# A change to a kernel

A Trainium2 kernel in raw Bass. Each change is traced through the code before it is run; then its result is given, and at the end why.

## The inputs

From the reference program:

~~~python
D_MODEL = 1024
BATCH = 1
SEQ = 512
DEPTH = 2
CHUNK = 64
N_MIXERS = 2
HEAD_SIZE = 64
N_HEADS = D_MODEL // HEAD_SIZE
D_FF = 4 * D_MODEL
CONV_WIDTH = 3
D_DECAY_LORA = 64
D_AAA_LORA = 64
D_MV_LORA = 32
D_GATE_LORA = 160
N_CONV_LAYERS = (DEPTH + 1) // 2
N_RWKV_LAYERS = DEPTH // 2
N_VRES = max(N_RWKV_LAYERS - 1, 0)
N_MOD = 6
NORM_EPS = 1e-6
GN_EPS = 64e-5
N_A_LAYERS = DEPTH // 2
N_B_LAYERS = DEPTH - N_A_LAYERS
GDN_HEADS = 8
GDN_DK = 128
GDN_DV = 128
GDN_KDIM = GDN_HEADS * GDN_DK
GDN_VDIM = GDN_HEADS * GDN_DV
QKV_DIM = 2 * GDN_KDIM + GDN_VDIM
GDN_PROJ_DIM = QKV_DIM + GDN_VDIM + 2 * GDN_HEADS
CONV_WIDTH_2 = 4
SB_HEADS = 8
SB_DH = D_MODEL // SB_HEADS
SB_DIM = SB_HEADS * SB_DH
Q_BLOCK = 128
D_FF_2 = -(-8 * D_MODEL // (3 * 256)) * 256
EPS = 1e-6
_drawn_inputs = setup_inputs
def setup_inputs(seed=0):
    out = dict(first_inputs(seed))
    for name, value in second_inputs(seed + 1).items():
        if name != "x":
            out[name + "_2"] = value
    return out
def setup_inputs(seed=0):
    import zlib
    import numpy as np
    out = dict(_drawn_inputs(seed))
    spreads = {}
    factors = {'rw_w1': 8.0,
     'rw_w2': 8.0,
     'rw_a0': 7.363,
     'rw_a1': 7.137,
     'rw_a2': 7.176,
     'rw_k_k': 2.97,
     'rw_ln_w': 7.011,
     'rw_ln_b': 8.0,
     'attn_norm_2': 5.245,
     'ffn_norm_2': 5.213,
     'gdn_o_gain_2': 8.0,
     'kv_norm_2': 24.507,
     'k_gain_2': 24.186,
     'sb_q_gain_2': 23.656}
    for name, (base, spread) in spreads.items():
        noise = np.random.default_rng([zlib.crc32(name.encode()), seed]).standard_normal(out[name].shape)
        drawn = base * np.exp(spread * noise) if base else spread * noise
        out[name] = __import__('jax').numpy.asarray(drawn.astype(out[name].dtype))
    for name, factor in factors.items():
        out[name] = (out[name] * factor).astype(out[name].dtype)
    return out
~~~

## The kernel

This version passes the check below. Parts that the changes do not touch are left out, as marked.

~~~python
from contextlib import ExitStack
import numpy as np
import concourse.bass as bass
from concourse import mybir
from concourse.alu_op_type import AluOpType as ALU
F32 = mybir.dt.float32
F32R = mybir.dt.float32r
ACT = mybir.ActivationFunctionType
SCRATCH = 4096
P = 128
T = 512
KT = 8
D = 1024
COLS = {}
def _cols():
    at = 0
    for name, n in [("c", 8), ("norm_g", 32), ("final_g", 8), ("ada_b", 96), ("conv_w", 24), ("mu", 48),
# ... lines 18 to 20 left out
        COLS[name] = (at, n)
        at += n
# ... lines 23 to 29 stand in the diff
    parts = []
    def put(name, a):
        TAB[name] = (sum(x.shape[1] for x in parts), a.shape[1])
        parts.append(np.ascontiguousarray(np.broadcast_to(a, (P, a.shape[1])), dtype=np.float32))
    put("ones", np.ones((P, P)))
    put("ident", (i == j))
    put("bones", (i // 64 == j // 64))
    put("tri", (i >= j))
    put("sup", (i < j))
# ... lines 39 to 45 stand in the diff
        put(f"lw{n}", (r // (2 * m) == j // (2 * m)) & (r % (2 * m) >= m) & (j % (2 * m) < m))
    put("up", (r // 2 == j // 2) & (r < j))
    put("gwm", np.concatenate([(r <= j), -1.0 * (r < j)], axis=1))
    return np.concatenate(parts, axis=1)
NTAB = tables().shape[1]
NSCAN = NTAB - NMAIN
STREAM = {
# ... lines 53 to 90 left out
        self.handle, self.n, self.value, self.final = handle, 0, {}, False
    def up(self, *step):
        self.n += 1
        if not self.final and step in self.value:
            raise ValueError(f"{self.handle.name} {step} counted twice")
        if self.final and self.value.get(step) != self.n:
            raise ValueError(f"{self.handle.name} {step} counted otherwise")
        self.value[step] = self.n
        return self.handle, 1
    def at(self, *step):
        return self.handle, (self.value[step] if self.final else 1)
# ... lines 102 to 105 left out
    def use(self, key, tally, *step, hold=False):
        while self.n % len(self.tiles) in self.held:
            self.n += 1
        i = self.n % len(self.tiles)
        self.n += 1
        if hold:
            self.held.add(i)
        if key in self.turn:
            raise ValueError(f"{key} planned twice")
        self.turn[key] = (i, self.last[i], tally)
        self.last[i] = (tally, step)
    def let_go(self, key):
        self.held.discard(self.turn[key][0])
    def tile(self, key):
        return self.tiles[self.turn[key][0]]
    def free(self, key):
        _, last, tally = self.turn[key]
        return last[0].at(*last[1]) if last else (tally.handle, 0)
class Nothing:
    def then_inc(self, sem, n):
        return self
# ... lines 127 to 133 left out
    def wait_ge(self, sem, value):
        pass
# ... lines 136 to 138 left out
    def wait_ge(self, sem, value):
        if self.reached.get(sem.name, 0) < value:
            self.reached[sem.name] = value
            self.e.wait_ge(sem, value)
# ... lines 143 to 149 left out
        self.activation, self.table = e.activation, e.preload_act_table_set
# ... lines 151 to 160 left out
def build(nc, x, cols, tab, w, lo2, out):
    ctx = ExitStack()
    with ctx:
        at = [SCRATCH + 128]
# ... lines 165 to 170 left out
        X = place("X", [P, KT, T], F32)
        hh_at = at[0]
        HH = place("HH", [P, KT, T], F32R)
        HL = place("HL", [P, KT, T], F32R)
# ... lines 175 to 182 left out
        CC = place("CC", [P, NCOL], F32)
        TB = place("TB", [P, NMAIN], F32)
        MOD = place("MOD", [P, 96], F32)
        ADA = place("ADA", [P, 2, 512], F32)
        EX = place("EX", [P, 512], F32)
        RST = place("RST", [P, T], F32)
        ACC = place("ACC", [P, T], F32)
        TMP = place("TMP", [P, 2, T], F32)
        SM = place("SM", [P, 64], F32)
# ... lines 192 to 195 left out
        CV = place("CV", [P, 2, T], F32, ar_at + 32768 + 16384 + 8192)
        def col(name, i=0):
# ... lines 198 to 204 stand in the diff
        def tb(name, rows=slice(0, P)):
            a, n = TAB[name]
            return TB[rows, a:a + n]
# ... lines 208 to 210 left out
        PS = [ctx.enter_context(nc.psum_tensor(f"ps{i}", [P, 512], F32)) for i in range(8)]
        def semaphore(name):
            return ctx.enter_context(nc.semaphore(name))
        s_x, s_cols, s_tab = semaphore("s_x"), semaphore("s_cols"), semaphore("s_tab")
# ... lines 215 to 218 left out
        def tally(name):
            tallies.append(Tally(semaphore(name)))
            return tallies[-1]
        mm, mod_mm, norm_mm = tally("dense_summed"), tally("mod_summed"), tally("norm_summed")
        scan_mm, gdn_mm, att_mm = tally("scan_summed"), tally("gdn_summed"), tally("att_summed")
        hi, half, out_act = tally("weight_high"), tally("input_high"), tally("out_activated")
        norm_act, square = tally("norm_activated"), tally("squared")
        scan_act, gdn_act, att_act = tally("scan_activated"), tally("gdn_activated"), tally("att_activated")
        lo, ada, mod = tally("weight_low"), tally("ada_weighted"), tally("mod_ready")
        norm_vec, out_vec, res = tally("norm_vector"), tally("out_vector"), tally("residual_added")
        scan_vec, gdn_vec, att_vec = tally("scan_vector"), tally("gdn_vector"), tally("att_vector")
        sumsq, scan_pool, gdn_pool = tally("squares_added"), tally("scan_pool"), tally("gdn_pool")
# ... lines 231 to 237 left out
        J = {"conv_in": runs("cin", 0, 12), "conv_out": runs("cout", 0, 4), "r": runs("rkv", 0, 4),
             "k": runs("rkv", 4, 4), "v": runs("rkv", 8, 4), "wo": runs("wo", 0, 4), "ab": runs("gab", 0, 1),
             "gout": runs("gout", 0, 4), "kk": runs("kv", 0, 4), "vv": runs("kv", 4, 4), "qq": runs("sq", 0, 4),
             "so": runs("so", 0, 4), "lora": runs("lwa", 0, 1) + runs("lg", 0, 1)}
# ... lines 242 to 279 left out
        big, sml, tmp = Ring(PS[0:4]), Ring(PS[4:8]), Ring([TMP[:, 0, :], TMP[:, 1, :]])
# ... lines 281 to 323 left out
        def halves(j):
            _, kt, c = shape(j)
# ... lines 326 to 360 left out
        def vector_gain(e, tag, g0, layer, which, s):
            a = 48 * layer + 8 * which
            g = COLS["norm_g"][0] + g0
            e.wait_ge(s_cols, 16)
            e.wait_ge(*mod.at(a // 4))
            e.wait_ge(*mod.at(a // 4 + 1))
            e.scalar_tensor_tensor(out=SM[:, s:s + 8], in0=MOD[:, a:a + 8], scalar=1.0, in1=CC[:, g:g + 8],
                                   op0=ALU.add, op1=ALU.mult).then_inc(*norm_vec.up(tag, "gain"))
# ... lines 369 to 395 stand in the diff
            e.activation(into, ps, ACT.Ln, scale=scale, bias=eps_col(eps)[0:n]).then_inc(*step.up(*key, "ln"))
            e.wait_ge(*step.at(*key, "ln"))
            e.activation(into, into, ACT.Exp, scale=-0.5).then_inc(*step.up(*key, "exp"))
            e.wait_ge(*step.at(*key, "exp"))
            e.activation(also, into, ACT.Square).then_inc(*step.up(*key, "sq"))
        def vector_rsqrt(e, into, also, ps, scale, eps, step, *key):
            e.scalar_tensor_tensor(out=also, in0=ps, scalar=eps / scale, in1=also, op0=ALU.add,
                                   op1=ALU.mult).then_inc(*step.up(*key, "r"))
            e.wait_ge(*step.at(*key, "r"))
# ... lines 405 to 419 stand in the diff
                tmp.use(("split", tag, k), norm_vec, tag, "lo", k)
        def vector_split(e, tag, gcol, bcol, of=None, ks=range(KT)):
            def low(k):
                e.wait_ge(*half.at(tag, k))
                t = tmp.tile(("split", tag, k))
                if bcol:
                    e.scalar_tensor_tensor(out=HL[:, k, :], in0=t, scalar=bcol(k), in1=HH[:, k, :].bitcast(F32),
                                           op0=ALU.add, op1=ALU.subtract).then_inc(*norm_vec.up(tag, "lo", k))
                else:
                    e.tensor_tensor(HL[:, k, :], t, HH[:, k, :].bitcast(F32),
                                    ALU.subtract).then_inc(*norm_vec.up(tag, "lo", k))
            e.wait_ge(s_cols, 16)
            e.wait_ge(*norm_vec.at(of or tag, "rstd"))
            for k in ks:
                e.wait_ge(*tmp.free(("split", tag, k)))
                e.scalar_tensor_tensor(out=tmp.tile(("split", tag, k)), in0=X[:, k, :], scalar=gcol(k),
                                       in1=RST[:, :], op0=ALU.mult,
                                       op1=ALU.mult).then_inc(*norm_vec.up(tag, "t", k))
                if k > ks[0]:
                    low(k - 1)
            low(ks[-1])
# ... lines 441 to 445 left out
                e.activation(HH[:, k, :], tmp.tile(("split", tag, k)), ACT.Identity,
                             bias=bcol(k) if bcol else 0.0).then_inc(*half.up(tag, k))
        def split_high(tag):
            return lambda k: half.at(tag, k)
        def split_low(tag):
            return lambda k: norm_vec.at(tag, "lo", k)
        def tensor_group(e, tag, n, group, k, H, L, high, low):
            j = J[tag][n]
            _, kt, c = shape(j)
# ... lines 455 to 461 left out
            for m in group:
                ps, cs = big.tile((tag, m)), slice(P * (m - first), P * (m - first) + P)
# ... lines 464 to 467 left out
            for m in group:
                ps, cs = big.tile((tag, m)), slice(P * (m - first), P * (m - first) + P)
# ... lines 470 to 472 left out
        def tensor_dense(e, tag, H, L, high, low, after=None, hooked=True, begun=0):
            for n, j in enumerate(J[tag]):
                tensor_columns(e, ("take", j))
                _, kt, c = shape(j)
                e.wait_ge(*lo.at(j))
                tiles = [n * (c // P) + i for i in range(c // P)]
                for group in ([tiles] if n == 0 else [[m] for m in tiles]):
                    for k in range(0 if n else begun, kt):
                        tensor_group(e, tag, n, group, k, H, L, high, low)
                    if after and hooked:
                        for m in group:
                            after(m)
        def plan_residual(tag, squares):
            for n, j in enumerate(J[tag]):
                plan_take(j)
# ... lines 488 to 495 stand in the diff
                per = shape(j)[2] // P
                for m in range(n * per, n * per + per):
                    ps = big.tile((tag, m))
# ... lines 499 to 680 left out
        def tensor_mlp(e, a):
            tensor_columns(e, ("need", f"mlp{a}"))
            tensor_rms(e, f"mlp{a}")
            for g in range(2):
                tensor_dense(e, f"up{a}{g}", HH, HL, split_high(f"mlp{a}"), split_low(f"mlp{a}"))
# ... lines 686 to 691 stand in the diff
                scalar_residual(e, f"down{a}{g}", then if g else None)
        def vector_mlp(e, a):
# ... lines 694 to 703 stand in the diff
                plan_take(j)
                big.use((tag, 2 * n), out_act, tag, "silu", n)
                tmp.use((tag, n), out_vec, tag, "low", n)
# ... lines 707 to 765 left out
        LORAS = ((0, 0, "W", ACT.Tanh, 0, 64), (0, 0, "A", ACT.Copy, 64, P), (1, 0, "G", ACT.Sigmoid, 0, P),
# ... lines 767 to 861 left out
                e.tensor_tensor(HL[:, k, :], tmp.tile(("split", "mix" + tag, k)), HH[:, k, :].bitcast(F32),
                                ALU.subtract).then_inc(*norm_vec.up("mix" + tag, "lo", k))
# ... lines 864 to 866 left out
                e.scalar_tensor_tensor(out=tmp.tile(("split", "mix" + tag, k)), in0=VV[:, k, :],
                                       scalar=col("mu", 8 * n + k), in1=HT[:, k, 1:T + 1], op0=ALU.mult,
                                       op1=ALU.add).then_inc(*norm_vec.up("mix" + tag, "t", k))
# ... lines 870 to 943 left out
        def rows(hh):
            return slice(64 * hh, 64 * hh + 64)
# ... lines 946 to 965 left out
        def in_turn(order, kinds, begun=None):
            begun = begun or {}
            for kind, m in order:
                if (kind, m) not in begun:
                    begun[kind, m] = kinds[kind](m)
                next(begun[kind, m], None)
# ... lines 972 to 1093 left out
                o = e.matmul(prep_b.tile(("at", m))[rows(hh), 64 * c:64 * c + 64], RI[b][rows(hh), c, 128:192],
                             tb("idk", rows(hh)), start=True, stop=True)
# ... lines 1096 to 1160 left out
            e.activation(RH[b][:, :, 64:128], h64(prep_b.tile(("at", m))[:, :]),
                         ACT.Copy).then_inc(*scan_act.up("at", m))
# ... lines 1163 to 1190 left out
            e.tensor_tensor_scan(T1, RM[:, :], T0, 0.0, ALU.mult, ALU.add).then_inc(*scan_vec.up("sums", m))
# ... lines 1192 to 1240 left out
            e.tensor_tensor(TT[b][:, :, :], BG[b][:, :, 128:192], over(tb2("up"), 8),
                            ALU.mult).then_inc(*scan_vec.up("t00", m))
# ... lines 1243 to 1478 left out
            e.tensor_tensor(HL[:, m, :], y, HH[:, m, :].bitcast(F32), ALU.subtract).then_inc(*scan_vec.up("low", m))
# ... lines 1480 to 1515 left out
        def scalar_rwkv(e):
            begun = scalar_projections(e)
# ... lines 1518 to 1521 left out
        def vector_rwkv(e):
            begun = vector_projections(e)
# ... lines 1524 to 1530 left out
        def pool_rwkv(e):
# ... lines 1532 to 1538 left out
            begun = {("pre", 0): pool_pre(e, 0)}
# ... lines 1540 to 1549 left out
        def inside(name, dims):
            size = (4 * int(np.prod(dims[1:])) + 31) // 32 * 32
            area[0] += size
            assert area[0] <= ar_at + 67648, name
            return place(name, dims, F32, area[0] - size)
        TG2 = inside("TG2", [P, NSCAN])
        UU = inside("UU", [P, 3, T + 3])
        ZZ = [inside("ZZ0", [P, T])[:, :], ADA[:, 0, :], ADA[:, 1, :]]
        GC = inside("GC", [P, 288])
# ... lines 1559 to 1565 stand in the diff
        E1 = ZZ[0]
        gdn_b, pro_b = Ring(PS[2:8]), Ring(PS[0:2])
        GCOL, GBETA = (GC[:, 32 * i:32 * i + 32].rearrange("p (c h) -> p c h", h=8) for i in range(2))
        GEND = GC[:, 64:128]
        GEG, GEK = (GC[:, 128 + 32 * i:160 + 32 * i].rearrange("p (c h) -> p c h", h=8) for i in range(2))
        DT2 = float(P) * P * 1e-6
        PAIRS = [(c2, p) for c2 in range(4) for p in range(2)]
# ... lines 1573 to 1582 left out
        def along(a, n):
# ... lines 1584 to 1602 stand in the diff
        def plan_settle(key, n):
# ... lines 1604 to 1608 left out
        def plan_project(h):
# ... lines 1610 to 1618 left out
        def plan_low(key):
            plan_settle(("low", key), 1)
            yield
        def plan_head(h):
# ... lines 1623 to 1644 left out
            gdn_b.use(("us", h), gdn_vec, "us", h)
# ... lines 1646 to 1678 stand in the diff
            for n, j in enumerate(J[f"gin{h}"]):
                tensor_columns(e, ("take", j))
                wh, wl = halves(j)
                for r in (2 * n, 2 * n + 1):
                    ps, c0 = pro_b.tile(("raw", h, r)), P * (r % 2)
                    e.wait_ge(*lo.at(j))
                    e.wait_ge(*pro_b.free(("raw", h, r)))
                    for k in range(KT):
                        e.wait_ge(*norm_vec.at("attn0", "lo", k))
                        for part, (a, b) in enumerate(((wh, HH), (wl, HH), (wh, HL))):
                            o = e.matmul(ps[:, :], a[:, k, c0:c0 + P], b[:, k, :], start=(k == 0 and part == 0),
                                         stop=(k == KT - 1 and part == 2))
                        if k == KT - 1:
                            o.then_inc(*mm.up(f"gin{h}", r))
                        yield
        def scalar_project(e, h):
            for n, j in enumerate(J[f"gin{h}"]):
                scalar_take(e, ("take", j))
                for r in (2 * n, 2 * n + 1):
                    for k in range(KT - 1):
                        yield
                    e.wait_ge(*mm.at(f"gin{h}", r))
                    if r < 3:
                        e.wait_ge(*(gdn_vec.at("c3", h - 1, r) if h else gdn_pool.at("pad")))
                        e.activation(UU[:, r, 3:T + 3], pro_b.tile(("raw", h, r))[:, :],
                                     ACT.Copy).then_inc(*gdn_act.up("raw", h, r))
                    else:
                        e.wait_ge(*(gdn_vec.at("of", h - 3) if h > 2 else gdn_vec.at("rows")))
                        e.activation(ZZ[h % 3], pro_b.tile(("raw", h, r))[:, :],
                                     ACT.Copy).then_inc(*gdn_act.up("raw", h, r))
                    yield
        def vector_project(e, h):
            for n, j in enumerate(J[f"gin{h}"]):
                vector_columns(e, ("take", j))
                vector_settle(e, ("take", j))
                for r in (2 * n, 2 * n + 1):
                    for k in range(KT):
                        yield
        def vector_late(e, key):
            vector_settle(e, ("low", key))
            yield
        def no_steps(_):
            return iter(())
        def tensor_head(e, h):
            S = SETS[h % 2]
            QK, VG, SG, XK, KD, AL = S["qk"], S["v"], S["s"], v4(S["e"][:, :]), v4(S["qk"][:, 1, :]), v4(S["g"][:, :])
            SQ, SK, XV, WT, OT = S["e"], S["w"], v4(S["v"][:, :]), S["w"], S["e"]
# ... lines 1726 to 1741 left out
                    o = e.matmul(gdn_b.tile(("sums", h))[:, 4 * r + c2:4 * r + c2 + 1], sq[:, P * c2:P * c2 + P],
                                 tb("ones")[:, 0:1], start=True, stop=True)
# ... lines 1744 to 1767 left out
            for lev in range(1, GDN_LEVELS):
# ... lines 1769 to 1775 left out
                if lev == 1:
                    e.wait_ge(*gdn_act.at("silu", h, 2))
                    e.wait_ge(*gdn_b.free(("vt", h)))
                    for c2 in range(4):
                        cs = slice(P * c2, P * c2 + P)
# ... lines 1781 to 1806 left out
                o = e.matmul(gdn_b.tile(("us", h))[rows(p), P * c2:P * c2 + P], TTh[rows(p), c2, :],
                             XV[rows(p), c2, :], start=True, stop=True)
            o.then_inc(*gdn_mm.up("us", h))
            for p in range(2):
                e.wait_ge(*gdn_b.free(("wt", h, p)))
            for c2, p in PAIRS:
                o = e.matmul(gdn_b.tile(("wt", h, p))[:, 64 * c2:64 * c2 + 64], XK[rows(p), c2, :],
                             TTh[rows(p), c2, :], start=True, stop=True)
# ... lines 1815 to 1850 stand in the diff
            e.wait_ge(*gdn_b.free(("ot", h)))
            for c2 in range(4):
                cs = slice(P * c2, P * c2 + P)
                o = e.transpose(gdn_b.tile(("ot", h))[:, cs], OT[:, cs], tb("ident"))
# ... lines 1855 to 1860 stand in the diff
            TN, DD = S["n"], S["u"]
            dst = [QK[:, 0, :], QK[:, 1, :], VG[:, :]]
            for r in range(3):
# ... lines 1864 to 1872 stand in the diff
            for r, sq in enumerate((SQ, SK)):
                e.wait_ge(*gdn_act.at("silu", h, r))
                e.activation(sq[:, :], dst[r], ACT.Square).then_inc(*gdn_act.up("square", h, r))
            e.table("natural_log_exp_and_others")
            e.wait_ge(*gdn_vec.at("least", h))
            e.activation(DD[:, :, :], DD[:, :, :], ACT.Exp).then_inc(*gdn_act.up("decays", h))
# ... lines 1879 to 1894 left out
            for p in range(2):
                e.wait_ge(*gdn_mm.at("wt", h, p))
# ... lines 1897 to 1910 stand in the diff
            e.activation(tiny(h, 7), tiny(h, 7), ACT.Exp, scale=-0.5).then_inc(*gdn_act.up("o", h, "exp"))
            e.wait_ge(*gdn_act.at("o", h, "exp"))
            e.activation(tiny(h, 8), tiny(h, 7), ACT.Square).then_inc(*gdn_act.up("o", h, "sq"))
# ... lines 1914 to 1921 left out
            e.tensor_tensor(into, into, also, ALU.mult).then_inc(*gdn_vec.up(*key, "rstd"))
        def vector_head(e, h):
            S = SETS[h % 2]
            QK, VG, SG, AL, OT, WT = S["qk"], S["v"], S["s"], v4(S["g"][:, :]), S["e"], S["w"]
            EE, XK, KD, XV = S["e"], v4(S["e"][:, :]), v4(S["qk"][:, 1, :]), v4(S["v"][:, :])
            TTh, TN, UN, DD = S["t"], S["n"], S["u"], S["u"]
            dst = [QK[:, 0, :], QK[:, 1, :], VG[:, :]]
            qs, sk, r_, nk, nk2, inv, kr, f, f2 = (tiny(h, i) for i in range(9))
# ... lines 1930 to 1936 stand in the diff
                e.tensor_scalar(dst[r], UU[:, r, 0:T], col("gconv", w0), None,
# ... lines 1938 to 1952 left out
            ps = gdn_b.tile(("sums", h))
# ... lines 1954 to 1977 left out
            e.tensor_tensor(TTh[:, :, :], AL[:, :, 64:128], bc(tg2("up")), ALU.mult).then_inc(*gdn_vec.up("t00", h))
# ... lines 1979 to 2004 left out
            e.tensor_copy(XV, v4(gdn_b.tile(("us", h))[:, :])).then_inc(*gdn_vec.up("us", h))
            yield
            for c in range(8):
                c2, p = c // 2, c % 2
                if c:
                    e.wait_ge(*gdn_mm.at("ws", h, c))
                    e.tensor_tensor(XV[rows(p), c2, :], XV[rows(p), c2, :], gdn_b.tile(("ws", h, c))[rows(p), 0:P],
                                    ALU.subtract).then_inc(*gdn_vec.up("vn", h, c))
# ... lines 2013 to 2024 stand in the diff
            e.wait_ge(*gdn_mm.at("o2", h))
            e.wait_ge(*gdn_vec.at("o1", h))
            e.tensor_tensor(OT[:, :], OT[:, :], gdn_b.tile(("o2", h))[:, :], ALU.add).then_inc(*gdn_vec.up("o2", h))
            yield
            e.wait_ge(*gdn_act.at("osq", h))
            e.tensor_reduce(f, v4(WT[:, :]), mybir.AxisListType.X, ALU.add).then_inc(*gdn_vec.up("osum", h))
# ... lines 2031 to 2040 left out
            e.wait_ge(*gdn_act.at("zs", h))
            e.scalar_tensor_tensor(out=OF[:, h, :], in0=gdn_b.tile(("ot", h))[:, :], scalar=col("o_gain"),
                                   in1=ZZ[h % 3], op0=ALU.mult, op1=ALU.mult).then_inc(*gdn_vec.up("of", h))
            yield
# ... lines 2045 to 2056 stand in the diff
            e.tensor_tensor(EE[:, :].rearrange("p (c m t) -> p c m t", c=4, m=2),
                            DD[:, :, None, :].broadcast_to((P, 4, 2, 64)),
                            tg2("gwm").rearrange("p (m t) -> p m t", m=2)[:, None, :, :].broadcast_to((P, 4, 2, 64)),
                            ALU.mult).then_inc(*gdn_pool.up("masked", h))
            yield
            e.wait_ge(*gdn_vec.at("t00", h))
            e.tensor_tensor(TTh[:, :, :], TTh[:, :, :], bc(tb("idk")), ALU.add).then_inc(*gdn_pool.up("t0", h))
            yield
        def out_high(k):
# ... lines 2066 to 2075 stand in the diff
            e.wait_ge(*sml.free(("gc",)))
            e.wait_ge(*sml.free(("betas",)))
# ... lines 2078 to 2082 left out
            ends = GG[0:8, :].rearrange("r (c t) -> r c t", t=64)[:, :, 63]
            for h in range(8):
# ... lines 2085 to 2104 stand in the diff
            e.wait_ge(*mm.at("ab", 0))
            e.activation(GG[32:40, :], ps[32:40, :], ACT.Sigmoid).then_inc(*gdn_act.up("beta"))
# ... lines 2107 to 2109 left out
            e.wait_ge(*gdn_act.at("abs"))
            e.activation(t[0:8, :], t[0:8, :], ACT.Exp, scale=-1.0).then_inc(*gdn_act.up("exp"))
# ... lines 2112 to 2123 stand in the diff
            e.tensor_tensor(HL[:, k, :], OF[:, k, :], HH[:, k, :].bitcast(F32),
# ... lines 2125 to 2137 stand in the diff
            e.tensor_scalar(E1[0:8, :], big.tile(("ab", 0))[0:8, :], col("dt_bias")[0:8], None,
                            ALU.add).then_inc(*gdn_vec.up("u"))
# ... lines 2140 to 2145 left out
            e.wait_ge(*gdn_vec.at("decay"))
            for c in range(8):
# ... lines 2148 to 2153 stand in the diff
            e.tensor_copy(GC[:, 64:128], sml.tile(("gc",))[:, 64:128]).then_inc(*gdn_vec.up("columns"))
            e.wait_ge(*gdn_vec.at("columns"))
            ends = GEND.rearrange("p (h c q) -> p q c h", h=8, q=2)
            for p in range(2):
# ... lines 2158 to 2173 stand in the diff
        QS = place("QS", [P, 8, T], F32, ar_at + 32768)
        SQ = place("SQ", [P, 2, T], F32, ar_at + 49152)
# ... lines 2176 to 2178 left out
        NORMED = {"kk": (KS, "k_gain"), "qq": (QS, "q_gain")}
# ... lines 2180 to 2221 left out
            e.matmul(sml.tile((tag, m))[:, :], tb("ones"), SQ[:, m % 2, :], start=True,
                     stop=True).then_inc(*att_mm.up(tag, m))
# ... lines 2224 to 2535 left out
        return np.concatenate(a, axis=0)
# ... lines 2537 to 2565 left out
    g2 = g["rw_g2"][0]
# ... lines 2567 to 2582 left out
~~~

## The check

Each version is built for the chip and then run in the instruction-level simulator with its race detector on. The run must end, and the outputs must be finite and agree with the reference within bounds. A version can fail by a data race, a semaphore race, a deadlock, NaN or inf, wrong values, a read of memory that it has not written, or a refusal by the build. The simulator fills memory that was never written with NaN and refuses most reads of bytes that still belong to an earlier tile. The race detector takes semaphore waits and drains, with what follows from them, as order. Queue order serves between TensorE's matmuls and transposes, except in the row-tile case below; on another engine it does not order a compute instruction's write after an earlier compute instruction's read, whatever the distance. It also counts as data races, when nothing orders them, two engines on one PSUM bank and 32-partition quadrant, reads included; two matmuls from different row tiles of one tiling mode into one bank and quadrant; and two Pool instructions in which different Q7 cores both read or both write the same 16 partitions, the cores being counted from each operand's start partition. A wait on an engine's compute instruction covers its earlier compute instructions. Most reads of SBUF or PSUM bytes last written under another tensor's name are refused, padding included.

## Change 1, to the kernel above

~~~diff
--- before.py
+++ after.py
@@ -23,7 +23,7 @@
     return at
 NCOL = _cols()
 TAB = {}
-NMAIN = 7 * P + 66
+NMAIN = 7 * P + 67
 def tables():
     i = np.arange(P)[:, None]
     j = np.arange(P)[None, :]
@@ -39,7 +39,7 @@
     put("supi", (i <= j))
     put("rwm", np.concatenate([(i % 64 <= j[:, :64]), (i % 64 < j[:, :64])], axis=1))
     put("idk", np.concatenate([np.eye(64), np.eye(64)], axis=0))
-    put("eps", np.array([[1e-6, 64e-5]]))
+    put("eps", np.array([[1e-6, 64e-5, 1e-12]]))
     r, j = i % 64, j[:, :64]
     for n in range(1, 6):
         m = 1 << n
@@ -198,7 +198,7 @@
             a, n = COLS[name]
             assert i < n
             return CC[:, a + i:a + i + 1]
-        EPS = {1e-6: 0, 64e-5: 1}
+        EPS = {1e-6: 0, 64e-5: 1, 1e-12: 2}
         def eps_col(v):
             a, _ = TAB["eps"]
             return TB[:, a + EPS[v]:a + EPS[v] + 1]
@@ -369,27 +369,62 @@
         def plan_squares(tag):
             for k in range(1, KT):
                 tmp.use(("square", tag, k), sumsq, tag, k)
+        def squares_of(tag):
+            return ("attn0", "final") if tag == "final" else (tag,)
+        def sums_of(tag):
+            return EX if tag == "attn0" else ACC
         def scalar_square(e, tag, k):
-            if k == 0:
-                e.activation(ACC[:, :], X[:, k, :], ACT.Square).then_inc(*square.up(tag, k))
-                return
-            e.wait_ge(*tmp.free(("square", tag, k)))
-            e.activation(tmp.tile(("square", tag, k)), X[:, k, :], ACT.Square).then_inc(*square.up(tag, k))
+            for t in squares_of(tag):
+                scale = 1.0
+                if t == "attn0":
+                    scale = SM[:, 56 + k:57 + k]
+                    e.wait_ge(*norm_vec.at("both", "root"))
+                if k:
+                    e.wait_ge(*tmp.free(("square", t, k)))
+                e.activation(tmp.tile(("square", t, k)) if k else sums_of(t)[:, :], X[:, k, :], ACT.Square,
+                             scale=scale).then_inc(*square.up(t, k))
         def pool_squares(e, tag):
             for k in range(1, KT):
-                e.wait_ge(*square.at(tag, k))
-                if k > 1:
-                    e.wait_ge(*sumsq.at(tag, k - 1))
-                e.tensor_tensor(ACC[:, :], ACC[:, :], tmp.tile(("square", tag, k)),
-                                ALU.add).then_inc(*sumsq.up(tag, k))
+                for t in squares_of(tag):
+                    e.wait_ge(*square.at(t, k))
+                    if k > 1:
+                        e.wait_ge(*sumsq.at(t, k - 1))
+                    e.tensor_tensor(sums_of(t)[:, :], sums_of(t)[:, :], tmp.tile(("square", t, k)),
+                                    ALU.add).then_inc(*sumsq.up(t, k))
+        def scalar_both(e):
+            g = CC[:, COLS["final_g"][0]:COLS["final_g"][0] + 8]
+            e.wait_ge(*norm_vec.at("both", "v"))
+            e.activation(SM[:, 48:56], SM[:, 56:64], ACT.Ln).then_inc(*norm_act.up("both", "ln"))
+            e.wait_ge(*norm_act.at("both", "ln"))
+            e.activation(SM[:, 48:56], SM[:, 48:56], ACT.Exp, scale=-0.5).then_inc(*norm_act.up("both", "exp"))
+        def vector_both(e):
+            a, b = COLS["final_g"][0], COLS["attn_norm"][0]
+            g, v, r, t = CC[:, a:a + 8], SM[:, 56:64], SM[:, 48:56], SM[:, 16:24]
+            e.wait_ge(s_cols, 16)
+            e.tensor_tensor(v, g, g, ALU.mult).then_inc(*norm_vec.up("both", "g2"))
+            e.wait_ge(*norm_vec.at("both", "g2"))
+            e.tensor_scalar(v, v, 1e-6, None, ALU.add).then_inc(*norm_vec.up("both", "v"))
+            yield
+            e.wait_ge(*norm_act.at("both", "exp"))
+            e.tensor_tensor(t, r, r, ALU.mult).then_inc(*norm_vec.up("both", "r2"))
+            e.wait_ge(*norm_vec.at("both", "r2"))
+            e.tensor_tensor(t, t, v, ALU.mult).then_inc(*norm_vec.up("both", "r"))
+            e.wait_ge(*norm_vec.at("both", "r"))
+            e.tensor_scalar(t, t, -0.5, 1.5, ALU.mult, ALU.add).then_inc(*norm_vec.up("both", "s"))
+            e.wait_ge(*norm_vec.at("both", "s"))
+            e.tensor_tensor(t, t, r, ALU.mult).then_inc(*norm_vec.up("both", "rstd"))
+            e.wait_ge(*norm_vec.at("both", "rstd"))
+            e.tensor_tensor(v, v, t, ALU.mult).then_inc(*norm_vec.up("both", "root"))
+            e.tensor_tensor(r, g, CC[:, b:b + 8], ALU.mult).then_inc(*norm_vec.up("both", "gain"))
+            yield
         def plan_rms(tag):
             sml.use(("rms", tag), norm_vec, tag, "r")
             tmp.use(("rms", tag), norm_vec, tag, "rstd")
-        def tensor_rms(e, tag):
+        def tensor_rms(e, tag, sums=ACC):
             e.wait_ge(s_tab, 16)
             e.wait_ge(*sumsq.at(tag, 7))
             e.wait_ge(*sml.free(("rms", tag)))
-            e.matmul(sml.tile(("rms", tag))[:, :], tb("ones"), ACC[:, :], start=True,
+            e.matmul(sml.tile(("rms", tag))[:, :], tb("ones"), sums[:, :], start=True,
                      stop=True).then_inc(*norm_mm.up(tag))
         def scalar_rsqrt(e, into, also, ps, scale, eps, step, *key):
             n = into.shape[0]
@@ -405,15 +440,15 @@
             e.tensor_scalar(also, also, -0.5 * scale, 1.5, ALU.mult, ALU.add).then_inc(*step.up(*key, "s"))
             e.wait_ge(*step.at(*key, "s"))
             e.tensor_tensor(into, into, also, ALU.mult).then_inc(*step.up(*key, "rstd"))
-        def scalar_rms(e, tag):
+        def scalar_rms(e, tag, eps=1e-6):
             e.table("natural_log_exp_and_others")
             e.wait_ge(*norm_mm.at(tag))
             e.wait_ge(*tmp.free(("rms", tag)))
-            scalar_rsqrt(e, RST[:, :], tmp.tile(("rms", tag)), sml.tile(("rms", tag))[:, :], 1.0 / D, 1e-6,
+            scalar_rsqrt(e, RST[:, :], tmp.tile(("rms", tag)), sml.tile(("rms", tag))[:, :], 1.0 / D, eps,
                          norm_act, tag)
-        def vector_rms(e, tag):
+        def vector_rms(e, tag, eps=1e-6):
             e.wait_ge(*norm_act.at(tag, "sq"))
-            vector_rsqrt(e, RST[:, :], tmp.tile(("rms", tag)), sml.tile(("rms", tag))[:, :], 1.0 / D, 1e-6,
+            vector_rsqrt(e, RST[:, :], tmp.tile(("rms", tag)), sml.tile(("rms", tag))[:, :], 1.0 / D, eps,
                          norm_vec, tag)
         def plan_split(tag):
             for k in range(KT):
@@ -488,8 +523,8 @@
                 per = shape(j)[2] // P
                 for m in range(n * per, n * per + per):
                     big.use((tag, m), res, tag, m)
-                    if squares and m:
-                        tmp.use(("square", squares, m), sumsq, squares, m)
+                    for t in squares_of(squares) if squares and m else ():
+                        tmp.use(("square", t, m), sumsq, t, m)
         def vector_residual(e, tag, gcol, layer, which):
             for n, j in enumerate(J[tag]):
                 vector_take(e, ("take", j))
@@ -686,6 +721,8 @@
                 tensor_dense(e, f"down{a}{g}", GH, GL, up_high(f"up{a}{g}"), up_low(f"up{a}{g}"))
         def scalar_mlp(e, a, before, then):
             scalar_rms(e, f"mlp{a}")
+            if a:
+                scalar_both(e)
             scalar_split(e, f"mlp{a}", lambda k: modcol(a, 3, k), before)
             for g in range(2):
                 scalar_up(e, f"up{a}{g}", (f"down{a}0", 7) if g else before)
@@ -694,10 +731,13 @@
             s = 16 + 16 * a
             vector_columns(e, ("need", f"mlp{a}"))
             vector_gain(e, f"mlp{a}", 16 * a + 8, a, 4, s)
+            both = vector_both(e) if a else iter(())
+            next(both, None)
             vector_rms(e, f"mlp{a}")
             vector_split(e, f"mlp{a}", lambda k: SM[:, s + k:s + k + 1], lambda k: modcol(a, 3, k))
             for g in range(2):
                 vector_up(e, f"up{a}{g}")
+                next(both, None)
                 vector_residual(e, f"down{a}{g}", lambda m: modcol(a, 5, m), a, 5)
         def plan_gate(tag):
             for n, j in enumerate(J[tag]):
@@ -1559,7 +1599,7 @@
         GG = EX
         SETS = []
         for b in range(2):
-            s = {"qk": inside(f"qk_{b}", [P, 2, T]), "s": inside(f"s_{b}", [P, P])}
+            s = {"qk": inside(f"qk_{b}", [P, 2, T]), "s": inside(f"s_{b}", [P, 8, P])}
             s.update({n: inside(f"{n}_{b}", [P, T]) for n in ("v", "e", "g", "w")})
             s.update({n: inside(f"{n}_{b}", [P, 4, 64]) for n in ("t", "n", "u")})
             SETS.append(s)
@@ -1584,19 +1624,23 @@
             return a[:, :, None].broadcast_to((P, 4, n))
         GDN_LEVELS, GDN_FRONT, GDN_BACK, GDN_PROJECT = 6, 21, 20, 32
         def gdn_order():
-            out = [("project", 0)] * GDN_PROJECT
+            ahead_ = [("project", h) for h in range(8) for _ in range(GDN_PROJECT)]
+            out, ahead_ = ahead_[:24], ahead_[24:]
             for h in range(9):
-                steps = []
-                if h:
-                    steps += [((i + 0.5) / GDN_BACK, 0, "head", h - 1) for i in range(GDN_BACK)]
-                if h < 7:
-                    steps += [((i + 0.5) / GDN_PROJECT, 1, "project", h + 1) for i in range(GDN_PROJECT)]
-                if h < 8:
-                    steps += [((i + 0.5) / GDN_FRONT, 2, "head", h) for i in range(GDN_FRONT)]
-                    steps += [((i + 0.9) / 6, 3, "low", (h, i)) for i in range(6)]
-                else:
-                    steps += [((i + 0.7) / 8, 3, "split", i) for i in range(7)]
-                out += [(kind, n) for _, _, kind, n in sorted(steps)]
+                for i in range(GDN_FRONT):
+                    if h and i < GDN_BACK:
+                        out.append(("head", h - 1))
+                    if h < 8:
+                        out.append(("head", h))
+                    n = (i + 1) * GDN_PROJECT // GDN_FRONT - i * GDN_PROJECT // GDN_FRONT
+                    out, ahead_ = out + ahead_[:n], ahead_[n:]
+                    if h < 8 and i % 3 == 2:
+                        out.append(("low", (h, i)))
+                    if h == 8:
+                        if i % 2 == 0 and i < 14:
+                            out.append(("split", i // 2))
+                        if i % 2 and i > 6:
+                            out.append(("gout", 0))
             return out + [("split", 7)]
         GDN = gdn_order()
         due, settled = [], {}
@@ -1646,33 +1690,38 @@
             gdn_b.use(("wt", h, 0), gdn_act, "wt", h, 0)
             gdn_b.use(("wt", h, 1), gdn_act, "wt", h, 1)
             yield
-            gdn_b.use(("o1", h), gdn_vec, "o1", h, hold=True)
-            gdn_b.use(("o2", h), gdn_vec, "o2", h, hold=True)
             for c in range(8):
                 if c:
                     gdn_b.use(("ws", h, c), gdn_vec, "vn", h, c)
                     yield
                 if c < 7:
                     gdn_b.use(("s", h, c), gdn_vec, "s", h, c)
-                yield
-            gdn_b.let_go(("o1", h))
-            gdn_b.let_go(("o2", h))
+                    yield
+            gdn_b.use(("o1", h), gdn_vec, "o1", h)
+            gdn_b.use(("o2", h), gdn_vec, "o2", h)
             yield
             yield
             gdn_b.use(("ot", h), gdn_vec, "of", h)
             yield
             yield
+        def plan_gout(_):
+            while big.n % 4:
+                big.n += 1
+            while True:
+                yield
         def plan_gdn():
-            plan_rms("final")
-            plan_squares("attn0")
             plan_rms("attn0")
             plan_split("attn0")
             plan_take(J["ab"][0])
+            while big.n % 4 < 2:
+                big.n += 1
             big.use(("ab", 0), gdn_vec, "u")
             tmp.use(("dt",), gdn_vec, "decay cum")
+            plan_rms("final")
             sml.use(("gc",), gdn_vec, "columns")
             sml.use(("betas",), gdn_vec, "betas")
-            in_turn(GDN, {"project": plan_project, "head": plan_head, "low": plan_low, "split": no_steps})
+            in_turn(GDN, {"project": plan_project, "head": plan_head, "low": plan_low, "split": no_steps,
+                          "gout": plan_gout})
             plan_settle("gdn", len(due))
             plan_residual("gout", "ffn0")
         def tensor_project(e, h):
@@ -1815,36 +1864,33 @@
                 if c2 == 3:
                     o.then_inc(*gdn_mm.up("wt", h, p))
             yield
-            e.wait_ge(*gdn_pool.at("zero", h))
-            e.wait_ge(*gdn_b.free(("o1", h)))
-            e.wait_ge(*gdn_b.free(("o2", h)))
-            po1, po2 = gdn_b.tile(("o1", h)), gdn_b.tile(("o2", h))
             for c in range(8):
                 c2, p = c // 2, c % 2
-                cs = slice(64 * c, 64 * c + 64)
                 if c:
                     e.wait_ge(*gdn_vec.at("s", h, c - 1))
                     e.wait_ge(*gdn_act.at("wt", h, p))
                     e.wait_ge(*gdn_b.free(("ws", h, c)))
-                    e.matmul(gdn_b.tile(("ws", h, c))[rows(p), 0:P], WT[:, cs], SG[:, :], start=True,
+                    e.matmul(gdn_b.tile(("ws", h, c))[rows(p), 0:P], WT[:, 64 * c:64 * c + 64], SG[:, c, :], start=True,
                              stop=True).then_inc(*gdn_mm.up("ws", h, c))
-                o = e.matmul(po1[rows(p), P * c2:P * c2 + P], QK[:, 0, cs], SG[:, :], start=True, stop=True)
-                if c == 7:
-                    o.then_inc(*gdn_mm.up("o1", h))
-                elif c:
-                    o.then_inc(*gdn_mm.up("read", h, c))
-                if c:
                     yield
-                e.wait_ge(*(gdn_vec.at("vn", h, c) if c else gdn_vec.at("us", h)))
                 if c < 7:
+                    e.wait_ge(*(gdn_vec.at("vn", h, c) if c else gdn_vec.at("us", h)))
                     e.wait_ge(*gdn_b.free(("s", h, c)))
                     e.matmul(gdn_b.tile(("s", h, c))[:, 0:P], KD[rows(p), c2, :], XV[rows(p), c2, :], start=True,
                              stop=True).then_inc(*gdn_mm.up("s", h, c))
-                o = e.matmul(po2[rows(p), P * c2:P * c2 + P], AL[rows(p), c2, 0:64], XV[rows(p), c2, :], start=True,
-                             stop=True)
-                if c == 7:
-                    o.then_inc(*gdn_mm.up("o2", h))
-                yield
+                    yield
+            e.wait_ge(*gdn_pool.at("zero"))
+            e.wait_ge(*gdn_b.free(("o1", h)))
+            for c in range(8):
+                o = e.matmul(gdn_b.tile(("o1", h))[rows(c % 2), P * (c // 2):P * (c // 2) + P],
+                             QK[:, 0, 64 * c:64 * c + 64], SG[:, c, :], start=True, stop=True)
+            o.then_inc(*gdn_mm.up("o1", h))
+            e.wait_ge(*gdn_b.free(("o2", h)))
+            e.wait_ge(*gdn_vec.at("vn", h, 7))
+            for c2, p in PAIRS:
+                o = e.matmul(gdn_b.tile(("o2", h))[rows(p), P * c2:P * c2 + P], AL[rows(p), c2, 0:64],
+                             XV[rows(p), c2, :], start=True, stop=True)
+            o.then_inc(*gdn_mm.up("o2", h))
             yield
             yield
             e.wait_ge(*gdn_vec.at("scaled", h))
@@ -1855,6 +1901,9 @@
             o.then_inc(*gdn_mm.up("ot", h))
             yield
             yield
+        def scalar_gate_z(e, h):
+            e.wait_ge(*gdn_act.at("raw", h, 3))
+            e.activation(ZZ[h % 3], ZZ[h % 3], ACT.Silu).then_inc(*gdn_act.up("zs", h))
         def scalar_head(e, h):
             S = SETS[h % 2]
             QK, VG, SQ, SK, WT, OT = S["qk"], S["v"], S["e"], S["w"], S["w"], S["e"]
@@ -1864,9 +1913,8 @@
                 yield
                 e.wait_ge(*gdn_vec.at("c3", h, r))
                 e.activation(dst[r], dst[r], ACT.Silu).then_inc(*gdn_act.up("silu", h, r))
-                if r == 2:
-                    e.wait_ge(*gdn_act.at("raw", h, 3))
-                    e.activation(ZZ[h % 3], ZZ[h % 3], ACT.Silu).then_inc(*gdn_act.up("zs", h))
+                if r == 2 and h:
+                    scalar_gate_z(e, h - 1)
                 yield
             if h > 1:
                 e.wait_ge(*gdn_mm.at("ot", h - 2))
@@ -1897,14 +1945,17 @@
                 e.activation(WT[:, :].rearrange("k (c q t) -> k q c t", q=2, t=64)[:, p],
                              v4(gdn_b.tile(("wt", h, p))[:, 0:256]), ACT.Copy).then_inc(*gdn_act.up("wt", h, p))
             yield
+            if h == 7:
+                scalar_gate_z(e, h)
             for c in range(8):
                 if c:
                     yield
-                yield
+                if c < 7:
+                    yield
+            e.table("natural_log_exp_and_others")
             e.wait_ge(*gdn_vec.at("o2", h))
             e.activation(WT[:, :], OT[:, :], ACT.Square).then_inc(*gdn_act.up("osq", h))
             yield
-            e.table("natural_log_exp_and_others")
             e.wait_ge(*gdn_vec.at("ss", h))
             e.activation(tiny(h, 7), tiny(h, 0), ACT.Ln).then_inc(*gdn_act.up("o", h, "ln"))
             e.wait_ge(*gdn_act.at("o", h, "ln"))
@@ -1930,7 +1981,7 @@
             if h > 1:
                 e.wait_ge(*gdn_mm.at("o1", h - 2))
                 e.wait_ge(*gdn_mm.at("o2", h - 2))
-            e.wait_ge(*gdn_pool.at("pad"))
+            e.wait_ge(*gdn_pool.at("zero"))
             for r in range(3):
                 w0 = 8 * r + h
                 e.wait_ge(*gdn_act.at("raw", h, r))
@@ -2013,12 +2064,11 @@
                     yield
                 if c < 7:
                     e.wait_ge(*gdn_mm.at("s", h, c))
-                    if c:
-                        e.wait_ge(*gdn_mm.at("read", h, c))
-                    e.scalar_tensor_tensor(out=SG[:, :], in0=SG[:, :], scalar=GEND[:, 8 * h + c:8 * h + c + 1],
+                    e.scalar_tensor_tensor(out=SG[:, c + 1, :], in0=SG[:, c, :],
+                                           scalar=GEND[:, 8 * h + c:8 * h + c + 1],
                                            in1=gdn_b.tile(("s", h, c))[:, 0:P], op0=ALU.mult,
                                            op1=ALU.add).then_inc(*gdn_vec.up("s", h, c))
-                yield
+                    yield
             e.wait_ge(*gdn_mm.at("o1", h))
             e.tensor_tensor(v4(OT[:, :]), v4(gdn_b.tile(("o1", h))[:, :]), along(GEG[:, :, h], P),
                             ALU.mult).then_inc(*gdn_vec.up("o1", h))
@@ -2045,12 +2095,8 @@
         def pool_head(e, h):
             S = SETS[h % 2]
             EE, DD, TTh = S["e"], S["u"], S["t"]
-            for _ in range(7):
-                yield
-            if h > 1:
-                e.wait_ge(*gdn_mm.at("o1", h - 2))
-            e.memset(S["s"][:, :], 0.0).then_inc(*gdn_pool.up("zero", h))
-            yield
+            for _ in range(8):
+                yield
             e.wait_ge(*gdn_vec.at("weighted", h))
             e.wait_ge(*gdn_mm.at("sums", h))
             e.wait_ge(s_gt, 16)
@@ -2066,10 +2112,18 @@
             return half.at("o", k)
         def out_low(k):
             return norm_vec.at("o", "lo", k)
+        def tensor_gout(e):
+            e.wait_ge(*lo.at(J["gout"][0]))
+            e.wait_ge(*gdn_act.at("raw", 7, 3))
+            for k in range(7):
+                tensor_group(e, "gout", 0, [0, 1], k, HH, HL, out_high, out_low)
+                yield
         def tensor_gdn(e):
+            project = tensor_project(e, 0)
+            tensor_rms(e, "attn0", EX)
+            tensor_dense(e, "ab", HH, HL, split_high("attn0"), split_low("attn0"))
             tensor_rms(e, "final")
-            tensor_rms(e, "attn0")
-            tensor_dense(e, "ab", HH, HL, split_high("attn0"), split_low("attn0"))
+            in_turn(GDN[:24], {"project": lambda h: project})
             ps = sml.tile(("gc",))
             e.wait_ge(*gdn_vec.at("decay cum"))
             e.wait_ge(*gdn_act.at("beta"))
@@ -2085,20 +2139,17 @@
                 o = e.matmul(ps[:, 64 + 8 * h:72 + 8 * h], tb("ident")[0:8, h:h + 1].broadcast_to((8, P)), ends,
                              start=True, stop=True)
             o.then_inc(*gdn_mm.up("rows"))
-            in_turn(GDN, {"project": lambda h: tensor_project(e, h), "head": lambda h: tensor_head(e, h),
-                          "low": no_steps, "split": no_steps})
-            tensor_dense(e, "gout", HH, HL, out_high, out_low)
+            in_turn(GDN[24:], {"project": lambda h: tensor_project(e, h), "head": lambda h: tensor_head(e, h),
+                               "low": no_steps, "split": no_steps, "gout": lambda _: tensor_gout(e)},
+                    {("project", 0): project})
+            tensor_dense(e, "gout", HH, HL, out_high, out_low, begun=7)
         def scalar_out(e, k):
             e.wait_ge(*mm.at("gin7", 3))
             e.wait_ge(*gdn_vec.at("of", k))
             e.activation(HH[:, k, :], OF[:, k, :], ACT.Identity).then_inc(*half.up("o", k))
             yield
         def scalar_gdn(e):
-            scalar_rms(e, "final")
-            for k in range(KT):
-                e.wait_ge(*norm_vec.at("final", "x", k))
-                scalar_square(e, "attn0", k)
-            scalar_rms(e, "attn0")
+            scalar_rms(e, "attn0", 1e-12)
             scalar_split(e, "attn0", None, ("down11", 7))
             scalar_take(e, ("take", J["ab"][0]))
             ps, t = big.tile(("ab", 0)), tmp.tile(("dt",))
@@ -2112,12 +2163,17 @@
             e.wait_ge(*gdn_act.at("exp"))
             e.activation(t[0:8, :], t[0:8, :], ACT.Ln, bias=1.0).then_inc(*gdn_act.up("ln"))
             e.activation(GC[0:8, 192:193], col("a_log")[0:8], ACT.Exp).then_inc(*gdn_act.up("a"))
+            e.wait_ge(*norm_vec.at("attn0", "t", 7))
+            scalar_rms(e, "final")
+            project = scalar_project(e, 0)
+            in_turn(GDN[:24], {"project": lambda h: project})
             e.wait_ge(*gdn_vec.at("rows"))
             e.activation(GC[:, 128:160], GC[:, 0:32], ACT.Exp).then_inc(*gdn_act.up("eg"))
             e.activation(GC[:, 160:192], GC[:, 160:192], ACT.Exp).then_inc(*gdn_act.up("ek"))
             e.activation(GC[:, 64:128], GC[:, 64:128], ACT.Exp).then_inc(*gdn_act.up("egl"))
-            in_turn(GDN, {"project": lambda h: scalar_project(e, h), "head": lambda h: scalar_head(e, h),
-                          "low": no_steps, "split": lambda k: scalar_out(e, k)})
+            in_turn(GDN[24:], {"project": lambda h: scalar_project(e, h), "head": lambda h: scalar_head(e, h),
+                               "low": no_steps, "split": lambda k: scalar_out(e, k), "gout": no_steps},
+                    {("project", 0): project})
             scalar_residual(e, "gout", "ffn0")
         def vector_out(e, k):
             e.wait_ge(*half.at("o", k))
@@ -2125,13 +2181,8 @@
                             ALU.subtract).then_inc(*norm_vec.up("o", "lo", k))
             yield
         def vector_gdn(e):
-            vector_rms(e, "final")
-            e.wait_ge(*norm_vec.at("final", "rstd"))
-            for k in range(KT):
-                e.scalar_tensor_tensor(out=X[:, k, :], in0=X[:, k, :], scalar=col("final_g", k), in1=RST[:, :],
-                                       op0=ALU.mult, op1=ALU.mult).then_inc(*norm_vec.up("final", "x", k))
-            vector_rms(e, "attn0")
-            vector_split(e, "attn0", lambda k: col("attn_norm", k), None)
+            vector_rms(e, "attn0", 1e-12)
+            vector_split(e, "attn0", lambda k: SM[:, 48 + k:49 + k], None)
             vector_take(e, ("take", J["ab"][0]))
             t = tmp.tile(("dt",))
             e.wait_ge(*gdn_act.at("beta"))
@@ -2148,6 +2199,13 @@
                 cs = slice(64 * c, 64 * c + 64)
                 o = e.tensor_tensor_scan(GG[0:8, cs], tb("ones")[0:8, 0:64], t[0:8, cs], 0.0, ALU.mult, ALU.add)
             o.then_inc(*gdn_vec.up("decay cum"))
+            vector_rms(e, "final")
+            e.wait_ge(*norm_vec.at("final", "rstd"))
+            for k in range(KT):
+                e.scalar_tensor_tensor(out=X[:, k, :], in0=X[:, k, :], scalar=col("final_g", k), in1=RST[:, :],
+                                       op0=ALU.mult, op1=ALU.mult).then_inc(*norm_vec.up("final", "x", k))
+            project = vector_project(e, 0)
+            in_turn(GDN[:24], {"project": lambda h: project})
             e.wait_ge(*gdn_mm.at("rows"))
             e.tensor_copy(GC[:, 32:64], sml.tile(("betas",))[:, 0:32]).then_inc(*gdn_vec.up("betas"))
             e.tensor_copy(GC[:, 0:32], sml.tile(("gc",))[:, 0:32])
@@ -2158,16 +2216,19 @@
                 o = e.tensor_tensor(GEK[rows(p)], ends[rows(p), p], GCOL[rows(p)], ALU.subtract)
             o.then_inc(*gdn_vec.up("rows"))
             e.wait_ge(*gdn_act.at("egl"))
-            in_turn(GDN, {"project": lambda h: vector_project(e, h), "head": lambda h: vector_head(e, h),
-                          "low": lambda key: vector_late(e, key), "split": lambda k: vector_out(e, k)})
+            in_turn(GDN[24:], {"project": lambda h: vector_project(e, h), "head": lambda h: vector_head(e, h),
+                               "low": lambda key: vector_late(e, key), "split": lambda k: vector_out(e, k),
+                               "gout": no_steps}, {("project", 0): project})
             vector_settle(e, "gdn")
             vector_residual(e, "gout", None, 0, 0)
         def pool_gdn(e):
-            pool_squares(e, "attn0")
             e.wait_ge(*mm.at("down11", 7))
             e.memset(UU[:, :, 0:3], 0.0).then_inc(*gdn_pool.up("pad"))
+            for b in range(2):
+                o = e.memset(SETS[b]["s"][:, 0, :], 0.0)
+            o.then_inc(*gdn_pool.up("zero"))
             in_turn(GDN, {"project": no_steps, "head": lambda h: pool_head(e, h), "low": no_steps,
-                          "split": no_steps})
+                          "split": no_steps, "gout": no_steps})
             pool_squares(e, "ffn0")
         KS = place("KS", [P, 8, T], F32, ar_at)
         VT = place("VT", [P, 4, D], F32, ar_at + 16384)
~~~

### Trace

1. Hunks in order.
- `NMAIN` 7P+67, `eps` gains 1e-12, `EPS` index 2.
- Squares of `final` and `attn0` are taken together, sums in `ACC` and `EX`; new `scalar_both`/`vector_both` on `SM` 16:24, 48:64; `tensor_rms` takes `sums`, rms takes `eps`.
- `plan_residual` plans both square tags in `tmp`.
- The mlp calls the new pieces.
- `s` grows from [P,P] to [P,8,P].
- `gdn_order` is rebuilt: 24 project steps first, 7 lows per head, 7 `gout` steps.
- `plan_head` drops held `o1`/`o2`; `plan_gout` and `plan_gdn` align `big`.
- Tensor, scalar, vector and pool heads: states kept per chunk, `o1`/`o2` at the end, `read` removed, one `zero`, `zs` moved.
- The tensor, scalar and vector gdn drivers are split at `GDN[:24]`.

2. Table. `ones` to `rwm` give 7*128, `idk` 64, `eps` 3: 7P+67. `NSCAN` is unchanged. `TB` takes 3852 bytes against 3848; both round to 3872 under 32-byte rounding. Consistent.

3. Algebra. With r = 1/sqrt(mean(x²)+e), y = g·x·r, so mean(y²)+e = r²(mean((g²+e)x²)+e²). The scale `SM[:, 56 + k:57 + k]` is sqrt(g²+1e-6), the eps is 1e-12, the gain is g·attn_norm, and the split reads X before the final norm. r cancels, so this matches the old pair of norms.

4. `vector_both`. Is any step unordered on VectorE? `g2`, `v`, `r2`, `r`, `s` and `rstd` are each waited before the next. `root` overwrites v, which was read by `r` (waited) and by the scalar Ln (covered by `exp`). `gain` overwrites r, last read by `rstd`, waited. ScalarE waits `v`, then `ln`. The generator runs its first part before `vector_rms("mlp1")` and its second after `vector_up("up10")`; ScalarE emits `exp` right after its rms, so no cycle. `SM` 16:24 held mlp0's gain, finished by then. Any other uses of `SM` 48:64 would be in left-out lines.

5. Squares. For k=0, `attn0` goes to EX and `final` to ACC. For k=1, 4, 7 the two `tmp` slots go attn0, final, as planned; each `free` is the pool add of k-1, and Pool adds in the same order. `square.up("attn0", k)` occurs once, since the old loop is deleted. EX becomes `GG`: `beta` waits `mm.at("ab", 0)`, later on TensorE than the rms matmul reading EX. Earlier uses of EX are left out.

6. In-place final X. Can VectorE write X before its own split reads finish? `scalar_rms(e, "final")` follows `e.wait_ge(*norm_vec.at("attn0", "t", 7))`, and VectorE waits `norm_act.at("final", "sq")` in `vector_rms`. That chain orders the X reads and the RST reuse. The same wait covers the earlier ScalarE square reads.

7. Start order. TensorE: rms attn0, ab, rms final, 24 project steps, gc. Project step 0 needs `lo` from VectorE, which comes before its final norm; the final norm needs ScalarE, which needs `norm_mm` final, issued earlier. No cycle. `raw(0,2)` reuses PS0 and waits `raw(0,0)`; ScalarE reaches it after rms final, with `pad` from Pool. Banks: `while big.n % 4 < 2` puts ab in PS2 or PS3, project in PS0/1, so ScalarE and VectorE reads of ab share no bank with project. Down11's reads of PS0/1 end before `sumsq attn0 7`, which rms attn0 awaited.

8. Step counts. The chunk part is 7+7 = 14 yields in plan, tensor, scalar and vector, down from 15. Pool keeps eight leading yields. Heads get 21+20 turns, one fewer step is needed, so nothing is cut off. Project: 24 + 7*32 + 8 = 256, all used.

9. States. VectorE at c=0 reads `SG[:, 0]`, zeroed once; it waits `gdn_pool.at("zero")` at the head's start. At c=3 it reads SG 3 and writes SG 4; `ws(3)` was waited, and TensorE issued it after `s(2)`, so SG 3 is ordered. `o1` reads SG 0..7: `zero` is waited, and `s(6)` at c=7. Removing `read` is closed, since a chunk's state is not overwritten inside a head. Head h+2 rewrites the set after `o1` and `o2` of h. `o2` waits `vn(7)`; its two row tiles write partitions 0:64 and 64:128, different quadrants. OT is written after `o1`; WT is written with OT's square after `o2`, past the last `ws`. The dropped Pool wait on `o1, h-2` protected the memset; Pool's other writes follow `weighted`, `sums` and `t00` of head h, behind VectorE's same wait.

10. Space. TG2 2048 (five lw, up, gwm: 512 columns), UU 6208, ZZ0 2048, GC 1152, two sets of 19456: 50368 bytes. If the left-out OF (16384) also lies inside, 66752, below 67648 by 896. This closes only if the left-out lines add nothing more.

11. Ring without holds. Six slots in PS2..7, `o1` and `o2` adjacent and so distinct. Each `free` names a reader issued near its writer in the same order on each engine; a cycle would need a reader placed beyond six later uses. In the printed chunk part `ws` and `s` are released in their own step. The front's uses are partly left out.

12. `zs`. `zs(h)` moves to head h+1 at r=2, near i=6; `of(h)` comes near the end of that iteration. `raw(h+3,3)` waits `of(h)`, so ZZ's third slot is safe. Head 7 does its own before the chunks.

13. `gout`. Odd i from 7 to 19 gives 7 steps; splits at i=0,2..12 precede them. Tiles 0 and 1 land in PS0/1 because `plan_gout` aligns `big.n`; `raw(7,3)` frees those banks. `begun=7` leaves only k=7. Could `lo` of the first gout weight arrive only after VectorE's turns, a deadlock? gin7's last take falls near i=15 of iteration 6, and nine `low` settles follow before h=8. The take-ahead depth is left out. PS2/3 for later tiles follow `of(7)` through k=7.

14. Forecast. No printed line yields a fault. The riskiest new access is the late `SG[:, c, :]` read in `o1`, closed by `zero`, `s(c-1)` and VectorE's `o1, h-2` wait. The residual risk is the early wait on gout's `lo`, then space and unseen uses of `SM` and EX. A pass is expected.

Verdict before the run: it passes the check (chance of passing: 77 in 100).

### Result

The version passed the check. It also gave the right result on a Trainium2 chip.

## Why change 1 passed

A near version failed with a data race:

~~~text
PsumBankConflict: PSUM bank conflict (core 0): Activation READ(ps0) and the earlier PE WRITE(ps0) both use PSUM bank 0, partitions 32-63, and nothing orders them: the earlier instruction is PE instruction #8892 and engine Activation is only synchronized with PE instructions through #8885.
Prior Instruction I-18067 :  PE Matmult out=[dt.float32@ps0_set:[[512, 128], [1, 512]]] in=[dt.float32r@HL_51_set+512:[[4096, 128], [1, 512]], dt.float32r@WH_53_set+256:[[6144, 128], [1, 128]]] start_tensor_calc=False stop_tensor_calc=False tile_size=(128, 128) tile_position=(0, 0) 
[cut]
~~~

From that version to this one:

~~~diff
--- before.py
+++ after.py
@@ -1714,4 +1714,6 @@
             plan_split("attn0")
             plan_take(J["ab"][0])
+            while big.n % 4 < 2:
+                big.n += 1
             big.use(("ab", 0), gdn_vec, "u")
             tmp.use(("dt",), gdn_vec, "decay cum")
~~~

The riskiest move is the early start of `project`. `in_turn(GDN[:24], {"project": lambda h: project})` now runs on TensorE before the gc matmuls' waits on `decay cum` and `beta`. In the kernel before the change, those waits put every project matmul after ScalarE's and VectorE's reads of the `ab` tile. `pro_b` is `Ring(PS[0:2])`, and a tile's first `free` in that ring is `(tally.handle, 0)`, so it orders nothing against `big`, which also owns PS0 and PS1.

`while big.n % 4 < 2` / `big.n += 1` closes this: `ab` goes to PS2 or PS3, disjoint from `pro_b`.

The near version lacks exactly those two lines. Its message pairs an Activation read of ps0 with a PE write fed by `HL_51_set+512` and `WH_53_set+256`, which fits `wh` times `HL` at k=1 of head 0's first project tile. The read, on partitions 32-63, is likely the Sigmoid on `ps[32:40, :]`. Activation is synchronized through #8885; one `final` rms matmul and six project matmuls later is #8892, the one named. The deciding rule, two engines on one bank and quadrant with nothing ordering them, is in the message and in the Trainium skill's PSUM page, which reports a hardware error for it. The near version on a chip: not run.

The trace in hindsight. The forecast was right. Step 7 decided it: it put `ab` in PS2 or PS3 and project in PS0/1, the separation whose loss the near run shows.

Step 5 is false at k=1: "each `free` is the pool add of k-1". k=0 writes `sums_of(t)` and takes no `tmp` slot, so k=1 waits on earlier `tmp` uses.

Step 13 is false as worded: "splits at i=0,2..12 precede them". Splits at 8, 10 and 12 follow the first `gout` turn at 7; what holds is that each split k, at 2k, precedes its own `gout` turn, at 7+2k.

Steps 4, 5, 10, 11 and 13 rested partly on left-out lines (`SM` 48:64, EX, OF, the ring's front uses, take depth); the pass settles these doubts for this version.

To carry over. When matmuls are moved ahead of waits in a kernel where two rings share PSUM banks, check which bank the other ring's still-read tile occupies, since a ring's first `free` orders nothing against the other ring.
